# A change to a kernel

A Trainium2 kernel in raw Bass. Each change is traced through the code before it is run; then its result is given, and at the end why.

## The inputs

From the reference program:

~~~python
D_MODEL = 1024
BATCH = 1
SEQ = 256
DEPTH = 1
DEC_BATCH = 8
DEC_SEQ = 1
PAST_LEN = 2048
PAGE_SIZE = 128
GLA_HEADS = 4
GLA_DK_T = D_MODEL // 2
GLA_DV_T = D_MODEL
GLA_DK = GLA_DK_T // GLA_HEADS
GLA_DV = GLA_DV_T // GLA_HEADS
GK_RANK = 16
GATE_NORMALIZER = 16.0
GLA_CHUNK = 64
D_GMLP = D_MODEL
MIX_HEADS = 4
MIX_DH = D_GMLP // MIX_HEADS
MIX_CHUNK = 128
N_EXPERTS = 32
TOP_K = 4
D_FF = D_MODEL
SWIGLU_LIMIT = 7.0
SWIGLU_ALPHA = 1.702
MOE_BLOCK = 128
D_PLE = 256
EPS = 1e-6
SPLIT_SIZES = (GLA_DK_T, GLA_DK_T, GLA_DV_T, GLA_DV_T, GK_RANK, D_GMLP, D_GMLP, D_MODEL, D_MODEL)
N_IN = 2 * GLA_DK_T + 2 * GLA_DV_T + GK_RANK + 2 * D_GMLP + 2 * D_MODEL
kernel_name = 'gla_gmlp_moe_hybrid_step'
_drawn_inputs = setup_inputs
def setup_inputs(seed: int = 0) -> dict:
    key = jax.random.key(seed)
    ks = jax.random.split(key, 32)
    def nrm(k, shape, scale):
        return jax.random.normal(k, shape, jnp.float32) * scale
    return {
        'x_prompt': nrm(ks[0], (BATCH, SEQ, D_MODEL), 1.0),
        'x_sample': nrm(ks[1], (DEC_BATCH, DEC_SEQ, D_MODEL), 1.0),
        'state_gla': nrm(ks[2], (DEPTH, DEC_BATCH, GLA_HEADS, GLA_DK, GLA_DV), 0.5),
        'p_prompt': nrm(ks[3], (DEPTH, BATCH, SEQ, D_PLE), 1.0),
        'p_sample': nrm(ks[4], (DEPTH, DEC_BATCH, DEC_SEQ, D_PLE), 1.0),
        'norm1_g': 1.0 + nrm(ks[5], (DEPTH, D_MODEL), 0.05),
        'w_in': nrm(ks[6], (DEPTH, D_MODEL, N_IN), D_MODEL ** -0.5),
        'w_gk2': nrm(ks[7], (DEPTH, GK_RANK, GLA_DK_T), GK_RANK ** -0.5),
        'b_gk': nrm(ks[8], (DEPTH, GLA_DK_T), 0.1),
        'gla_norm_g': 1.0 + nrm(ks[9], (DEPTH, GLA_DV), 0.05),
        'v_norm_g': 1.0 + nrm(ks[10], (DEPTH, D_GMLP), 0.05),
        'v_norm_b': nrm(ks[11], (DEPTH, D_GMLP), 0.02),
        'w_sp': nrm(ks[12], (DEPTH, MIX_HEADS, MIX_CHUNK, MIX_CHUNK), MIX_CHUNK ** -0.5),
        'b_sp': 1.0 + nrm(ks[13], (DEPTH, MIX_HEADS, MIX_CHUNK), 0.1),
        'w_o': nrm(ks[14], (DEPTH, D_MODEL, D_MODEL), D_MODEL ** -0.5),
        'norm2_g': 1.0 + nrm(ks[15], (DEPTH, D_MODEL), 0.05),
        'w_router': nrm(ks[16], (DEPTH, D_MODEL, N_EXPERTS), D_MODEL ** -0.5),
        'b_router': nrm(ks[17], (DEPTH, N_EXPERTS), 0.01),
        'w_gate': nrm(ks[18], (DEPTH, N_EXPERTS, D_MODEL, D_FF), D_MODEL ** -0.5),
        'b_gate': nrm(ks[19], (DEPTH, N_EXPERTS, D_FF), 0.01),
        'w_up': nrm(ks[20], (DEPTH, N_EXPERTS, D_MODEL, D_FF), D_MODEL ** -0.5),
        'b_up': nrm(ks[21], (DEPTH, N_EXPERTS, D_FF), 0.01),
        'w_down': nrm(ks[22], (DEPTH, N_EXPERTS, D_FF, D_MODEL), D_FF ** -0.5),
        'b_down': nrm(ks[23], (DEPTH, N_EXPERTS, D_MODEL), 0.01),
        'norm3_g': 1.0 + nrm(ks[24], (DEPTH, D_MODEL), 0.05),
        'w_ple_gate': nrm(ks[25], (DEPTH, D_MODEL, D_MODEL), D_MODEL ** -0.5),
        'w_ple_proj': nrm(ks[26], (DEPTH, D_PLE, D_MODEL), D_PLE ** -0.5),
        'final_g': 1.0 + nrm(ks[27], (D_MODEL,), 0.05),
    }
def setup_inputs(seed=0):
    import zlib
    import numpy as np
    out = dict(_drawn_inputs(seed))
    spreads = {}
    factors = {'b_gate': 8.0, 'b_up': 8.0, 'b_down': 8.0, 'norm3_g': 7.173}
    for name, (base, spread) in spreads.items():
        noise = np.random.default_rng([zlib.crc32(name.encode()), seed]).standard_normal(out[name].shape)
        drawn = base * np.exp(spread * noise) if base else spread * noise
        out[name] = __import__('jax').numpy.asarray(drawn.astype(out[name].dtype))
    for name, factor in factors.items():
        out[name] = (out[name] * factor).astype(out[name].dtype)
    return out
~~~

## The kernel

This version passes the check below. Parts that the changes do not touch are left out, as marked.

~~~python
from contextlib import ExitStack
import numpy as np
import concourse.bass as bass
from concourse import mybir
F32 = mybir.dt.float32
I32 = mybir.dt.int32
U32 = mybir.dt.uint32
ALU = mybir.AluOpType
ACT = mybir.ActivationFunctionType
AX = mybir.AxisListType
P = 128
EPS = 1e-6
GLA_CHUNK = 64
TOP_K = 4
# ... lines 15 to 19 left out
FRONT_SLOTS = 6
# ... lines 21 to 24 left out
def hybrid_step(nc, x_prompt, x_sample, state_gla, p_prompt, p_sample, norm1_g, w_in, w_gk2, b_gk, gla_norm_g,
# ... lines 26 to 28 left out
    L, D = x_prompt.shape[1:]
    NS = x_sample.shape[0]
    T = L + NS
    NB = L // P
    KT = D // P
    H, DK, DV = state_gla.shape[2:]
    RANK = w_gk2.shape[1]
    E = w_gate.shape[1]
    MH = w_sp.shape[1]
    DP = p_prompt.shape[3]
    PK = DP // P
# ... lines 40 to 44 left out
    BLOCKS = [(b, P, b * P) for b in range(NB)] + [(NB, NS, L)]
# ... lines 46 to 54 left out
    NFRONT = len(ztiles) // 2
    ZBANKS = 4
# ... lines 57 to 65 stand in the diff
        [[("dS", c, 0), ("dS", c, 1)] for c in range(NCH)] + [[("o", b, 0), ("o", b, 1)] for b in range(NB)]
    for f in range(KT):
        plan += z("vg", f) + [("vT", KT - 1) if f == 0 else ("vgT", f - 1)] + between[f]
# ... lines 69 to 77 left out
    misc = [x for x in plan if x[0] != "z"]
    mpos = {x: n for n, x in enumerate(misc)}
    mby = ["scalar" if x[0] in ("gk", "xT", "pT", "kdT", "o", "so", "soT") or x == "gk" else "vector" for x in misc]
    ctx = ExitStack()
    with ctx:
        def sb(name, shape, dt=F32):
            return ctx.enter_context(nc.sbuf_tensor(name, shape, dt))
        def sem(name):
            return ctx.enter_context(nc.semaphore(name))
        bank = [ctx.enter_context(nc.psum_tensor(f"bank{i}", [P, 512], F32)) for i in range(8)]
# ... lines 88 to 97 left out
        ident = sb("ident", [P, P])
        ones = sb("ones", [P, P])
        two_eyes = sb("two_eyes", [P, CAP])
        before = sb("before", [P, P])
        upto = sb("upto", [P, P])
        vecT = sb("vecT", [P, 40])
        biasT = sb("biasT", [P, 2 * KT * E])
        iota_c = sb("iota_c", [P, P])
        iota_e = sb("iota_e", [P, E])
# ... lines 107 to 113 left out
        pT = sb("pT", [P, PK * T])
        g2row = sb("g2row", [P, D])
# ... lines 116 to 120 left out
        w00 = sb("w00", [NS, MH])
        dw = sb("dw", [NS, MH * NS])
# ... lines 123 to 125 left out
        by_k = [s.rearrange("p (k f) -> p k f", k=2) for s in slot]
        by_col = [s.rearrange("p (k f) -> p k f", k=KT) for s in slot]
        biasv = view(biasT, 0, 2, KT, E)
        rankv, wtsv = view(rank, 0, NB + 1, E + 1), view(wts, 0, NB + 1, E + 1)
        wrtv, pTv = view(wrt, 0, KT, E), view(pT, 0, PK, T)
# ... lines 131 to 136 left out
        x_tok = front_buffer(NB + 1, D)
# ... lines 138 to 152 left out
        WT = front_buffer(MH, P, late=True)
# ... lines 154 to 156 left out
        nT, acc = view(regA, 0, KT, T), view(regA, 0, KT, T)
        bias_rows = view(regB, 0, 2, D)
        o_tok, x2 = view(regB, 0, NB + 1, D), view(regB, 0, NB + 1, D)
        xn, vn, hgT = view(regC, 0, NB + 1, D), view(regC, 0, NB + 1, D), view(regC, 0, KT, T)
        mixT = view(regD, 0, KT, T)
        wgk, wgk2, gkT = view(regD, 0, KT, RANK), view(regD, P, H * DK), view(regD, P + H * DK, T)
        vrows, wsp = view(regD, 1024, P), view(regD, 1024 + P, MH, P)
        p_tok = view(sb("p_tok", [P, (NB + 1) * DP]), 0, NB + 1, DP)
        vngrow, vnbrow, bspT = view(regE, 0, D), view(regE, D, D), view(regE, 2 * D, H, T)
        junk = view(ring, at_junk, D)
# ... lines 167 to 170 left out
        pwT = view(regE, 0, KT, T)
# ... lines 172 to 177 left out
        xss, xrs = small_tile(NB + 1), small_tile(NB + 1)
# ... lines 179 to 182 left out
        hss, hrs = small_tile(2 * (NB + 1)), small_tile(NB + 1)
# ... lines 184 to 186 left out
        def route_tile(*shape):
            rt[0] += int(np.prod(shape))
            assert rt[0] <= (NB + 1) * D
            return view(regC, rt[0] - int(np.prod(shape)), *shape)
        lg = route_tile(NB + 1, E)
        m8, ew = route_tile(NB + 1, 8), route_tile(NB + 1, TOP_K)
        idx = route_tile(NB + 1, 8)
# ... lines 194 to 207 stand in the diff
        st_stored = [sem(f"st_stored{s}") for s in range(2)]
        sp_stored, vn_stored, y_stored = sem("sp_stored"), sem("vn_stored"), sem("y_stored")
        consts_ready = sem("consts_ready")
        pool_step, dve_step, act_step = sem("pool_step"), sem("dve_step"), sem("act_step")
        z_done, misc_done, chunk_used = sem("z_done"), sem("misc_done"), sem("chunk_used")
        z_free = {"scalar": sem("z_free_scalar"), "vector": sem("z_free_vector")}
        misc_free = {"scalar": sem("misc_free_scalar"), "vector": sem("misc_free_vector")}
        x_squares, x_scale_sum, x_root = sem("x_squares"), sem("x_scale_sum"), sem("x_root")
# ... lines 216 to 222 left out
        dw_ready, bsp_ready = sem("dw_ready"), sem("bsp_ready")
        kmask_ready, st_ready = sem("kmask_ready"), sem("st_ready")
# ... lines 225 to 235 stand in the diff
            sem(n) for n in ("gate_done", "gate_free", "gate_pre", "gate_act", "h3_ready"))
        ysq_ready, y_stat, y_sum, y_root, yrow_done = (
# ... lines 238 to 260 left out
        def freed(by, free, n):
            return free[by[n]], by[:n + 1].count(by[n])
        def zcount(tile):
            return zpos[tile] + 1
        def mcount(x):
            return mpos[x] + 1
        def zbank(tile):
            return bank[zpos[tile] % ZBANKS]
        def mbank(x):
            return bank[ZBANKS + mpos[x] % ZBANKS]
# ... lines 271 to 276 stand in the diff
            w = K3[c // 4][0]
            return w[0, e, (c % 4) * 2 * P:(c % 4 + 1) * 2 * P, :].rearrange("(k p) f -> p k f", p=P)
        def chained(eng, s, base=0):
            n = [0]
            def link(ins):
                ins.then_inc(s, 1)
                n[0] += 1
                eng.wait_ge(s, base + n[0])
            link.count = n
            return link
        block = ctx.enter_context(nc.Block())
        @block.sync
# ... lines 289 to 295 stand in the diff
                    sp.wait_ge(z_done, 2 * (n - FRONT_SLOTS + 1))
                w = w_o[0] if kind == "wo" else w_in[0]
                c0 = zcol[kind] + f * P
                sp.dma_start(by_col[n % FRONT_SLOTS], w[:, c0:c0 + 2 * P].rearrange("(k p) f -> p k f", p=P))\
                    .then_inc(slot_loaded[n % FRONT_SLOTS], 16)
            sp.wait_ge(z_done, 2 * (NFRONT - FRONT_SLOTS + 1))
            sp.dma_start(by_k[NFRONT % FRONT_SLOTS], w_ple_proj[0].rearrange("(k p) f -> p k f", p=P))\
                .then_inc(slot_loaded[NFRONT % FRONT_SLOTS], 16)
            def load(m):
                sp.dma_start(by_k[m % SLOTS], chunk_source(m // PER_EXPERT, m % PER_EXPERT))\
                    .then_inc(slot_loaded[m % SLOTS], 16)
            for m in range(SLOTS):
                if m == NFRONT % FRONT_SLOTS:
                    sp.wait_ge(pw_done, KT)
                elif m < FRONT_SLOTS:
                    sp.wait_ge(z_done, 2 * (max(range(m, NFRONT, FRONT_SLOTS)) + 1))
                elif m == FRONT_SLOTS:
                    sp.wait_ge(misc_done, mcount(("so", NS - 1)))
                    sp.wait_ge(sp_stored, 16)
                    sp.wait_ge(o_ready, 2)
                elif m == SLOTS - LATE_SLOTS:
                    sp.wait_ge(a_done, KT)
                    sp.wait_ge(st_stored[0], 16 * NS // 2)
                    sp.wait_ge(st_stored[1], 16 * NS // 2)
# ... lines 320 to 343 left out
            for b, rows, t0 in BLOCKS:
# ... lines 345 to 347 left out
                sp.dma_start(dst, x2[0:rows, b, :]).then_inc(y_stored, 16)
            sp.wait_ge(y_stored, 16 * len(BLOCKS))
        @block.gpsimd
        def _(pool):
# ... lines 352 to 366 left out
            pool.tensor_tensor(two_eyes[:, :], ident[:, 0:CAP], ident[:, CAP:P], ALU.add)
            link(pool.tensor_copy(attmask, upto[:, :]))
            link(pool.memset(attmask[0:GLA_CHUNK, GLA_CHUNK:P], 0.0))
            pool.iota(iota_c[:, :], [[0, 2], [1, CAP]], base=0, channel_multiplier=0, allow_small_or_imprecise_dtypes=True)
# ... lines 371 to 382 stand in the diff
                pool.tensor_tensor(vn[0:rows, b, :], vn[0:rows, b, :], vnbrow[0:rows, :], ALU.add)\
                    .then_inc(vn_ready, 1)
            pool.wait_ge(vn_ready, NB + 1)
            pool.dma_start(mix_v_sample[0, :, 0, :], vn[0:NS, NB, :]).then_inc(vn_stored, 16)
# ... lines 387 to 389 left out
            for b in range(NS):
# ... lines 391 to 393 left out
                if b + 2 < NS:
                    pool.wait_ge(st_stored[b % 2], 16 * (b // 2 + 1))
                    pool.wait_ge(misc_done, mcount(("so", b)))
# ... lines 397 to 400 left out
            pool.wait_ge(misc_done, mcount(("oT", KT - 1)))
            pool.memset(x2[:, NB, :], 0.0)
            pool.wait_ge(b_done, KT)
            pool.memset(SWT[1], 0.0)
            pool.wait_ge(z_done, zcount(("wo", KT - 1)))
# ... lines 406 to 411 stand in the diff
            pool.wait_ge(st_stored[1], 16 * NS // 2)
        @block.tensor
        def _(pe):
            mm = nc.tensor.matmul
            turn = nc.tensor.transpose
            def z_tile(kind, f):
                n = zpos[(kind, f)]
                if n >= ZBANKS:
                    pe.wait_ge(*freed(zby, z_free, n - ZBANKS))
                chunk, half = n // 2, n % 2
                s = chunk % FRONT_SLOTS
                if half == 0:
                    pe.wait_ge(slot_loaded[s], 16 * (chunk // FRONT_SLOTS + 1))
                if (kind, f) == ("k", 0):
                    pe.wait_ge(misc_free["vector"], mby[:mcount(("nT", KT - 1))].count("vector"))
# ... lines 427 to 433 left out
            def misc_step(x):
# ... lines 435 to 444 left out
                elif kind in ("nT", "xT"):
                    src = xn if kind == "nT" else x_tok
# ... lines 447 to 470 left out
                elif kind in ("vT", "vgT"):
                    tile = ("v" if kind == "vT" else "vg", f)
                    pe.wait_ge(*freed(zby, z_free, zpos[tile]))
                    src = t[f % 2 + (2 if kind == "vgT" else 0)]
                    for b, rows, t0 in BLOCKS:
                        ins = turn(out[0:rows, b * P:(b + 1) * P], src[:, t0:t0 + rows], ident[:, :])
                elif kind == "kdT":
                    pe.wait_ge(gla_in_ready, 1)
                    b, rows, t0 = BLOCKS[f]
                    src = kdT if f < NB else kT
                    for h in range(H):
                        ins = turn(out[0:rows, h * DK:(h + 1) * DK], src[:, h, t0:t0 + rows], ident[:, :])
                elif kind == "att":
                    t0 = f * P
# ... lines 485 to 496 left out
                elif kind == "o":
# ... lines 498 to 500 left out
                    for h in (2 * i, 2 * i + 1):
# ... lines 502 to 504 left out
                        for c in (2 * b, 2 * b + 1):
                            if c > 0:
                                r0, t0 = c * GLA_CHUNK % P, c * GLA_CHUNK
# ... lines 508 to 522 left out
                elif kind == "soT":
                    if f == 0:
                        pe.wait_ge(*freed(mby, misc_free, mpos[("so", NS - 1)]))
                    for j in range(4):
                        ins = turn(out[0:NS, j * P:(j + 1) * P], oST[:, 4 * f + j, :], ident[:, :])
                elif kind == "mix":
                    if f == 0:
                        pe.wait_ge(vn_ready, NB + 1)
                        pe.wait_ge(dw_ready, 1)
# ... lines 532 to 536 left out
                elif kind == "oT":
                    pe.wait_ge(o_ready, 2)
                    for b, rows, t0 in BLOCKS:
                        ins = turn(out[:, t0:t0 + rows], o_tok[0:rows, b, f * P:(f + 1) * P], ident[0:rows, 0:rows])
                ins.then_inc(misc_done, 1)
            for x in plan:
                if x[0] == "z":
# ... lines 544 to 562 stand in the diff
                        f = i * HALF + j
                        ins = turn(bank[2 + 2 * b + i][0:rows, j * P:(j + 1) * P], hTv[:, f, t0:t0 + rows], ident[:, :])
                    ins.then_inc(hrow_done, 1)
            pe.wait_ge(hg_ready, KT)
# ... lines 567 to 584 stand in the diff
                    for n in range(2):
                        for i in range(2):
                            ins = mm(bank[banks[n]][i * CAP:(i + 1) * CAP, :], lhs[:, k + i, :],
# ... lines 588 to 605 left out
            def scatter(ps, n, parity):
                pe.wait_ge(ps.y_ready, n + 1)
                for f in range(KT):
                    if f >= 4:
                        pe.wait_ge(ps.added, n * KT + f - 3)
                    mm(bank[4 + f % 4][:, 0:T], y_rows[:, f * P:(f + 1) * P], SWT[parity][:, :],
                       start=True, stop=True).then_inc(ps.scattered, 1)
            def main_chunks(u, i, c0, c1):
# ... lines 614 to 625 stand in the diff
                    j = i * UNROLL + u
                    pe.wait_ge(main.xe_ready, j + 1)
# ... lines 628 to 690 left out
        def _(dve):
            v = nc.vector
            link = chained(dve, dve_step)
            def vec(row, rows=P):
                return vecT[0:rows, row:row + 1]
            def empty(x):
                assert mby[mpos[x]] == "vector"
                return misc_free["vector"]
            dve.wait_ge(misc_done, mcount("vec"))
            v.tensor_copy(vecT[:, 0:40], mbank("vec")[:, 0:40]).then_inc(empty("vec"), 1)
            dve.wait_ge(misc_free["vector"], 1)
            dve.wait_ge(x_squares, NB + 1)
            for b, rows, _ in BLOCKS:
                ins = v.tensor_scalar(xrs[0:rows, b:b + 1], xss[0:rows, b:b + 1], 1.0 / D, EPS, ALU.mult, ALU.add)
            ins.then_inc(x_scale_sum, 1)
            dve.wait_ge(x_root, 1)
# ... lines 707 to 709 left out
            for b, rows, _ in BLOCKS:
                ins = v.tensor_scalar(xn[0:rows, b, :], x_tok[0:rows, b, :], xrs[0:rows, b:b + 1], None, ALU.mult)
            ins.then_inc(xn_ready, 1)
            for f in range(KT):
# ... lines 714 to 729 stand in the diff
                ins.then_inc(empty(("la", h)), 1)
            dve.wait_ge(*freed(mby, misc_free, mpos[("la", H - 1)]))
# ... lines 732 to 739 left out
            for h in range(H):
                bh = bT[:, h, 0:L].rearrange("p (c s) -> p c s", c=NCH)
                ins = v.tensor_tensor(kdT[:, h, 0:L].rearrange("p (c s) -> p c s", c=NCH),
# ... lines 743 to 748 stand in the diff
                v.tensor_copy(decay[:, h, :], e1[:, h, GLA_CHUNK - 1:L:GLA_CHUNK])
            v.tensor_copy(sdecay, e1[:, :, L:T])
            v.scalar_tensor_tensor(qT[:, :, 0:L], qT[:, :, 0:L], float(DK) ** -0.5, e1[:, :, 0:L], ALU.mult, ALU.mult)
# ... lines 752 to 754 left out
            v.tensor_tensor(kdT[:, :, 0:L], kdT[:, :, 0:L], kT[:, :, 0:L], ALU.mult).then_inc(gla_in_ready, 1)
            dve.wait_ge(gla_in_ready, 1)
            def rows_from(kind, f, out):
                x = (kind, f)
                dve.wait_ge(misc_done, mcount(x))
                v.tensor_copy(out[:, 0:NB, f * P:(f + 1) * P],
                              mbank(x)[:, 0:NB * P].rearrange("p (b f) -> p b f", b=NB))
                v.tensor_copy(out[0:NS, NB, f * P:(f + 1) * P], mbank(x)[0:NS, NB * P:(NB + 1) * P])\
                    .then_inc(empty(x), 1)
            def att_step(b):
                x = ("att", b)
                dve.wait_ge(misc_done, mcount(x))
                for h in range(H):
                    ins = v.copy_predicated(att[:, b, h, :], attmask.bitcast(I32), mbank(x)[:, h * P:(h + 1) * P])
                ins.then_inc(empty(x), 1)
                dve.wait_ge(*freed(mby, misc_free, mpos[x]))
                dve.sem_inc(att_ready, 1)
# ... lines 772 to 854 left out
            for x in misc:
                if mby[mpos[x]] == "vector" or x in (("soT", 1),):
# ... lines 857 to 871 left out
                    elif kind == "mix":
                        if at[0] == 0:
                            dve.wait_ge(bsp_ready, 1)
# ... lines 875 to 883 left out
            for f in range(KT):
                dve.wait_ge(z_done, zcount(("wo", f)))
                if f == 0:
                    dve.wait_ge(*freed(mby, misc_free, mpos[("xT", KT - 1)]))
                v.tensor_tensor(hTv[:, f, :], hTv[:, f, :], zbank(("wo", f))[:, 0:T], ALU.add).then_inc(h_ready, 1)
                dve.wait_ge(h_ready, f + 1)
                v.tensor_scalar(hgT[:, f, :], hTv[:, f, :], vec(KT + f), None, ALU.mult).then_inc(hg_ready, 1)
                dve.sem_inc(z_free["vector"], 1)
            dve.wait_ge(h_squares, 2 * (NB + 1))
            for b, rows, _ in BLOCKS:
                ins = v.tensor_tensor(hrs[0:rows, b:b + 1], hss[0:rows, 2 * b:2 * b + 1], hss[0:rows, 2 * b + 1:2 * b + 2],
                                      ALU.add)
            link(ins)
            for b, rows, _ in BLOCKS:
# ... lines 898 to 911 stand in the diff
                ins = v.max(m8[0:rows, b, :], lg[0:rows, b, :])
            link(ins)
            for b, rows, _ in BLOCKS:
                v.tensor_scalar(negm[0:rows, b:b + 1], m8[0:rows, b, 0:1], -1.0, None, ALU.mult).then_inc(top_ready, 1)
            for b, rows, _ in BLOCKS:
                ins = v.max_index(idx[0:rows, b, :].bitcast(U32), m8[0:rows, b, :], lg[0:rows, b, :])
            link(ins)
# ... lines 919 to 924 stand in the diff
            link(ins)
            for b, rows, _ in BLOCKS:
                ins = v.tensor_scalar(ew[0:rows, b, :], ew[0:rows, b, :], esum[0:rows, b:b + 1], None, ALU.mult)
# ... lines 928 to 944 stand in the diff
                if offset is None:
                    at_rank = lambda b: rankv[:, b, col]
# ... lines 947 to 958 left out
            def rows_out(ps, item, chunks, b):
                dve.wait_ge(ps.used, through(ps, item, chunks))
                v.tensor_copy(rows_sb[:, 512:1024], bank[b][:, :]).then_inc(ps.rows_vector, 1)
# ... lines 962 to 972 left out
            def up_step(ps, item, col):
# ... lines 974 to 976 left out
                v.scalar_tensor_tensor(gs, us, 1.0, sg, ALU.add, ALU.mult).then_inc(ps.mid_ready, 1)
            def add_y(ps, n):
                for f in range(KT):
                    dve.wait_ge(ps.scattered, n * KT + f + 1)
                    v.tensor_tensor(acc[:, f, :], acc[:, f, :], bank[4 + f % 4][:, 0:T], ALU.add)\
                        .then_inc(ps.added, 1)
# ... lines 983 to 996 stand in the diff
            link(v.tensor_tensor_scan(nov_end, ones[:, 0:E], nov, 0.0, ALU.mult, ALU.add))
            ends = nov_end.unsqueeze(1).to_broadcast([P, MAX_OV, E])
            link(v.tensor_tensor(ovt, ends, iota_c[:, 0:MAX_OV].unsqueeze(2).to_broadcast([P, MAX_OV, E]), ALU.is_le))
# ... lines 1000 to 1072 left out
        def _(act):
            a = nc.scalar.activation
            link = chained(act, act_step)
            for i, (x, n) in enumerate(((norm1_g[0], KT), (norm2_g[0], KT), (norm3_g[0], KT), (final_g, KT),
                                        (b_gk[0], H), (gla_norm_g[0], DV // P))):
                if i == 0:
                    act.wait_ge(pool_step, 1)
                r0 = [0, KT, 2 * KT, 3 * KT, 4 * KT, 4 * KT + H][i]
# ... lines 1081 to 1086 stand in the diff
            for b, rows, t0 in BLOCKS:
                src = p_prompt[0, 0, t0:t0 + rows, :] if b < NB else p_sample[0, :, 0, :]
                act.dma_start(p_tok[0:rows, b, :], src).then_inc(ld_p, 16)
            for m, x in enumerate((b_gate, b_up)):
                act.dma_start(bias_rows[0:E, m, :], x[0]).then_inc(ld_bias, 16)
            act.dma_start(vngrow, v_norm_g.to_broadcast([P, D])).then_inc(ld_rows, 16)
            act.dma_start(vnbrow, v_norm_b.to_broadcast([P, D])).then_inc(ld_rows, 16)
            act.dma_start(bspT[:, :, 0:P], b_sp.to_broadcast([P, MH, P])).then_inc(ld_rows, 16)
# ... lines 1095 to 1110 stand in the diff
                act.wait_ge(z_done, zcount(tile))
                if kind in ("k", "q"):
                    a((kT if kind == "k" else qT)[:, f, :], p, ACT.Copy).then_inc(free, 1)
                elif kind == "v":
                    if f >= 2:
                        act.wait_ge(misc_done, mcount(("vT", f - 2)))
                    a(t[f % 2], p, ACT.Copy).then_inc(free, 1)
                elif kind == "vg":
                    if f >= 2:
                        act.wait_ge(misc_done, mcount(("vgT", f - 2)))
                    a(t[2 + f % 2], p, ACT.Gelu).then_inc(free, 1)
                elif kind in ("u", "gb"):
                    if f >= 2:
                        act.wait_ge(b_done, f - 1)
                    else:
                        act.wait_ge(misc_done, mcount(("vT" if kind == "u" else "vgT", KT - 1)))
# ... lines 1127 to 1142 left out
            def misc_out(x):
# ... lines 1144 to 1160 left out
                elif kind == "o":
# ... lines 1162 to 1164 left out
                    for h in (2 * i, 2 * i + 1):
                        a(ojunk[h % 2], o_tok[:, b, h * DV:(h + 1) * DV], ACT.Square,
                          accum_out=oss[:, b * H + h:b * H + h + 1]).then_inc(o_squares, 1)
# ... lines 1168 to 1172 left out
                elif kind == "soT":
                    a(o_tok[0:NS, NB, f * 512:(f + 1) * 512], p[0:NS, :], ACT.Copy).then_inc(free, 1)
                    if f == 1:
                        act.wait_ge(*freed(mby, misc_free, mpos[x]))
                        for h in range(H):
                            ins = a(ojunk[h][0:NS, :], o_tok[0:NS, NB, h * DV:(h + 1) * DV], ACT.Square,
                                    accum_out=oss[0:NS, NB * H + h:NB * H + h + 1])
                        ins.then_inc(o_squares, 1)
                        act.wait_ge(o_sum, 2)
                        a(ors[0:NS, NB * H:], ors[0:NS, NB * H:], ACT.Sqrt).then_inc(o_root, 1)
            for x in plan:
# ... lines 1184 to 1188 left out
                if x == ("z", "q", 0):
                    act.wait_ge(abs_ready, 1)
                    link(a(e1, e1, ACT.Exp, scale=-1.0))
                    a(e1, e1, ACT.Ln, bias=1.0).then_inc(la_ready, 1)
                if x == ("z", "v", 0):
                    act.wait_ge(cum_ready, 1)
                    a(e1, bT, ACT.Exp, scale=1.0 / GATE_NORMALIZER).then_inc(decays_ready, 1)
                    a(keT[:, :, 0:L], bT[:, :, 0:L], ACT.Exp, scale=-1.0 / GATE_NORMALIZER).then_inc(decays_ready, 1)
                    act.wait_ge(back_ready, 1)
                    a(kdT[:, :, 0:L], kdT[:, :, 0:L], ACT.Exp, scale=1.0 / GATE_NORMALIZER).then_inc(decays_ready, 1)
                if x == ("z", "u", 0):
                    act.wait_ge(vn_var, 1)
                    for b, rows, _ in BLOCKS:
                        ins = a(vrs[0:rows, b:b + 1], vrs[0:rows, b:b + 1], ACT.Sqrt)
# ... lines 1203 to 1211 stand in the diff
                    if b > 0:
                        act.wait_ge(h_squares, 2 * b + i - 1)
                    a(hjunk[(2 * b + i) % 2][0:rows, :], bank[2 + 2 * b + i][0:rows, :], ACT.Square,
                      accum_out=hss[0:rows, 2 * b + i:2 * b + i + 1]).then_inc(h_squares, 1)
            act.wait_ge(h_sum, 1)
# ... lines 1217 to 1226 stand in the diff
                a(SWT[parity], bank[1][:, 0:T], ACT.Copy).then_inc(ps.xe_ready, 1)
            def rows_out(ps, item, chunks, b):
                base = PER_EXPERT if ps is extra else 0
                act.wait_ge(ps.used, item * PER_EXPERT + (chunks + base))
                a(rows_sb[:, 0:512], bank[b][:, :], ACT.Copy).then_inc(ps.rows_scalar, 1)
            def sigmoid(ps, item):
                act.wait_ge(ps.g_ready, item + 1)
                a(sg, gs, ACT.Sigmoid, scale=ALPHA).then_inc(ps.sig_ready, 1)
# ... lines 1235 to 1240 left out
            act.wait_ge(wT_done, 1)
            link(a(SWT[1][0:E, :], bank[0][0:E, 0:T], ACT.Copy))
            act.wait_ge(ld_bdown, 16)
            act.sem_inc(main.y_ready, 1)
# ... lines 1245 to 1306 left out
~~~

## The check

Each version is built for the chip and then run in the instruction-level simulator with its race detector on. The run must end, and the outputs must be finite and agree with the reference within bounds. A version can fail by a data race, a semaphore race, a deadlock, NaN or inf, wrong values, a read of memory that it has not written, or a refusal by the build. The simulator fills memory that was never written with NaN and refuses most reads of bytes that still belong to an earlier tile.

## Change 1, to the kernel above

~~~diff
--- before.py
+++ after.py
@@ -57,9 +57,9 @@
     zby = ["vector" if kind in ("r", "wo") else "scalar" for kind, _ in ztiles]
     def z(kind, *fs):
         return [("z", kind, f) for f in fs]
-    plan = ["vec"] + [("nT", f) for f in range(KT)] + ["gk"] + [("xT", f) for f in range(KT)] + \
-        [("bias", 0), ("bias", 1)] + [("pT", k) for k in range(PK)] + ["wsp"] + z("k", *range(H)) + \
-        [("la", h) for h in range(H)] + z("q", *range(H)) + z("v", 0)
+    plan = ["vec"] + [("nT", f) for f in range(KT)] + ["gk"] + z("k", *range(H)) + [("la", h) for h in range(H)] + \
+        z("q", *range(H)) + [("xT", f) for f in range(KT)] + [("bias", 0), ("bias", 1)] + \
+        [("pT", k) for k in range(PK)] + ["wsp"] + z("v", 0)
     for f in range(1, KT):
         plan += z("v", f) + [("vT", f - 1)]
     between = [[("kdT", 0), ("kdT", 1), ("kdT", 2)], [("att", 0), ("att", 1)]] + \
@@ -194,14 +194,15 @@
         idx_f = route_tile(NB + 1, TOP_K)
         esum = route_tile(NB + 1)
         negm = route_tile(NB + 1)
-        hit = route_tile(TOP_K, E)
+        hit = route_tile(NB + 1, TOP_K, E)
         selm = route_tile(NB + 1, E)
         cnt, nov, nov_end = sb("cnt", [P, E])[:], sb("nov", [P, E])[:], sb("nov_end", [P, E])[:]
         ovt = view(regE, (KT + 2) * T, MAX_OV, E)
         sqT, n3T, y3T = view(regC, 0, KT, T), view(regD, 0, KT, T), view(regA, 0, KT, T)
         gt = [view(regC, (KT + i) * T, T) for i in range(3)]
         rb = view(regE, KT * T, T)
-        ld_x, ld_vec, ld_gk, ld_bias, ld_p = sem("ld_x"), sem("ld_vec"), sem("ld_gk"), sem("ld_bias"), sem("ld_p")
+        ld_x = [sem(f"ld_x{b}") for b in range(NB + 1)]
+        ld_vec, ld_gk, ld_bias, ld_p = sem("ld_vec"), sem("ld_gk"), sem("ld_bias"), sem("ld_p")
         ld_wsp, ld_rows, ld_router = sem("ld_wsp"), sem("ld_rows"), sem("ld_router")
         slot_loaded = [sem(f"slot_loaded{s}") for s in range(SLOTS)]
         st_loaded = [sem(f"st_loaded{s}") for s in range(2)]
@@ -225,11 +226,11 @@
         b_done, a_done = sem("b_done"), sem("a_done")
         r_sig = sem("r_sig")
         h_ready, hg_ready, hrow_done, router_done = sem("h_ready"), sem("hg_ready"), sem("hrow_done"), sem("router_done")
-        h_squares, h_sum, h_root = sem("h_squares"), sem("h_sum"), sem("h_root")
+        h_squares, h_sum, h_root, hrs_ready = sem("h_squares"), sem("h_sum"), sem("h_root"), sem("hrs_ready")
         top_ready, top_exp, sel_ready, rank_done = sem("top_ready"), sem("top_exp"), sem("sel_ready"), sem("rank_done")
         zeros_ready, x2_ready, table_ready = sem("zeros_ready"), sem("x2_ready"), sem("table_ready")
         pw_done, pw_ready = sem("pw_done"), sem("pw_ready")
-        ld_bdown, wT_done = sem("ld_bdown"), sem("wT_done")
+        ld_bdown, wT_done, wts_ready, x2_scaled = sem("ld_bdown"), sem("wT_done"), sem("wts_ready"), sem("x2_scaled")
         h2_ready, sq_ready, rms_done, rms_sum, rms_root = (
             sem(n) for n in ("h2_ready", "sq_ready", "rms_done", "rms_sum", "rms_root"))
         gate_done, gate_free, gate_pre, gate_act, h3_ready = (
@@ -271,6 +272,8 @@
         FRONT_LOADS = [len(range(s, NFRONT + 1, FRONT_SLOTS)) for s in range(FRONT_SLOTS)] + [0] * (SLOTS - FRONT_SLOTS)
         def expert_loads(m):
             return 16 * (FRONT_LOADS[m % SLOTS] + m // SLOTS + 1)
+        RANKS = (NB + 1) * E
+        PW_EARLY = 5
         LAST = E * PER_EXPERT
         K3 = [(w_gate, "gate"), (w_up, "up"), (w_down, "down")]
         def chunk_source(e, c):
@@ -289,7 +292,9 @@
         def _(sp):
             for b, rows, t0 in BLOCKS:
                 src = x_prompt[0, t0:t0 + rows, :] if b < NB else x_sample[:, 0, :]
-                sp.dma_start(x_tok[0:rows, b, :], src).then_inc(ld_x, 16)
+                sp.dma_start(x_tok[0:rows, b, :], src).then_inc(ld_x[b], 16)
+            sp.wait_ge(ld_vec, 16 * 6)
+            sp.wait_ge(ld_gk, 32)
             for n in range(NFRONT):
                 kind, f = ztiles[2 * n]
                 if n >= FRONT_SLOTS:
@@ -371,12 +376,12 @@
             link(pool.iota(iota_e[:, :], [[1, E]], base=0, channel_multiplier=0, allow_small_or_imprecise_dtypes=True))
             pool.memset(rank[:, :], -1.0)
             pool.memset(wts[:, :], 0.0).then_inc(consts_ready, 1)
+            pool.wait_ge(ld_rows, 16 * 3)
+            link(pool.tensor_copy(bspT[:, :, P:2 * P], bspT[:, :, 0:P]))
+            pool.tensor_copy(bspT[:, :, L:T], bspT[:, :, 0:1].to_broadcast([P, H, NS])).then_inc(bsp_ready, 1)
             for b in range(2):
                 pool.dma_start(st[:, b, :].rearrange("p (h v) -> p h v", h=H),
                                state_gla[0, b].rearrange("h k v -> k h v")).then_inc(st_loaded[b], 16)
-            pool.wait_ge(ld_rows, 16 * 3)
-            link(pool.tensor_copy(bspT[:, :, P:2 * P], bspT[:, :, 0:P]))
-            pool.tensor_copy(bspT[:, :, L:T], bspT[:, :, 0:1].to_broadcast([P, H, NS])).then_inc(bsp_ready, 1)
             for b, rows, _ in BLOCKS:
                 pool.wait_ge(vn_scaled, b + 1)
                 link(pool.tensor_tensor(vn[0:rows, b, :], vn[0:rows, b, :], vngrow[0:rows, :], ALU.mult))
@@ -406,6 +411,9 @@
             pool.memset(y_rows, 0.0).then_inc(zeros_ready, 1)
             pool.wait_ge(zeros_ready, 1)
             pool.dma_start(y_rows[0:E, :], b_down[0]).then_inc(ld_bdown, 16)
+            for b in range(NB):
+                pool.wait_ge(x2_scaled, b + 1)
+                pool.tensor_tensor(x2[:, b, :], x2[:, b, :], g2row[:, :], ALU.mult).then_inc(x2_ready, 1)
             pool.wait_ge(vn_stored, 16)
             pool.wait_ge(sp_stored, 16)
             pool.wait_ge(st_stored[0], 16 * NS // 2)
@@ -544,19 +552,16 @@
                     z_tile(*x[1:])
                 else:
                     misc_step(x)
-            for n in range(len(misc) - ZBANKS, len(misc)):
-                pe.wait_ge(*freed(mby, misc_free, n))
-            s_pw = NFRONT % FRONT_SLOTS
-            pe.wait_ge(slot_loaded[s_pw], 16 * FRONT_LOADS[s_pw])
-            for f in range(KT):
-                if f >= 4:
-                    pe.wait_ge(pw_ready, f - 3)
+            def pw_tile(f):
+                if f > 0:
+                    pe.wait_ge(pw_ready, f)
                 for k in range(PK):
-                    ins = mm(bank[4 + f % 4][:, 0:T], by_k[s_pw][:, k, f * P:(f + 1) * P], pTv[:, k, :],
+                    ins = mm(bank[0][:, 0:T], by_k[s_pw][:, k, f * P:(f + 1) * P], pTv[:, k, :],
                              start=(k == 0), stop=(k == PK - 1))
                 ins.then_inc(pw_done, 1)
             pe.wait_ge(h_ready, KT)
-            pe.wait_ge(pw_ready, KT)
+            for n in range(len(misc) - ZBANKS, len(misc)):
+                pe.wait_ge(*freed(mby, misc_free, n))
             for b, rows, t0 in BLOCKS:
                 for i in range(2):
                     for j in range(HALF):
@@ -567,18 +572,24 @@
             pe.wait_ge(ld_router, 48)
             for b, rows, t0 in BLOCKS:
                 for k in range(KT):
-                    ins = mm(bank[0][0:rows, b * E:(b + 1) * E], hgT[:, k, t0:t0 + rows], wrtv[:, k, :],
+                    ins = mm(bank[1][0:rows, b * E:(b + 1) * E], hgT[:, k, t0:t0 + rows], wrtv[:, k, :],
                              start=(k == 0), stop=(k == KT - 1))
             ins.then_inc(router_done, 1)
+            s_pw = NFRONT % FRONT_SLOTS
+            pe.wait_ge(slot_loaded[s_pw], 16 * FRONT_LOADS[s_pw])
+            for f in range(PW_EARLY):
+                pw_tile(f)
             pe.wait_ge(sel_ready, 1)
             for b in range(NB + 1):
                 for c in range(b + 1):
-                    mm(bank[1][:, b * E:(b + 1) * E], (before if c == b else ones)[:, :], selm[:, c, :],
+                    mm(bank[1][:, RANKS + b * E:RANKS + (b + 1) * E], (before if c == b else ones)[:, :], selm[:, c, :],
                        start=(c == 0), stop=(c == b))
             for c in range(NB + 1):
-                ins = mm(bank[1][:, (NB + 1) * E:(NB + 2) * E], ones[:, :], selm[:, c, :],
+                ins = mm(bank[1][:, RANKS + (NB + 1) * E:RANKS + (NB + 2) * E], ones[:, :], selm[:, c, :],
                          start=(c == 0), stop=(c == NB))
             ins.then_inc(rank_done, 1)
+            for f in range(PW_EARLY, KT):
+                pw_tile(f)
             def weights_step(ps, banks, lhs, chunks):
                 for s, loaded, value, k in chunks:
                     pe.wait_ge(loaded, value)
@@ -614,12 +625,14 @@
                 loads = 16 * UNROLL * PER_EXPERT // SLOTS
                 return [(r % SLOTS, slot_loaded[r % SLOTS], i * loads + expert_loads(r), 2 * (r % 4))
                         for r in range(u * PER_EXPERT + c0, u * PER_EXPERT + c1)]
-            pe.wait_ge(x2_ready, 1)
+            pe.wait_ge(pw_ready, KT)
             pe.wait_ge(zeros_ready, 1)
+            pe.wait_ge(wts_ready, 1)
             for b, rows, t0 in BLOCKS:
                 ins = turn(bank[0][0:E, t0:t0 + rows], wtsv[0:rows, b, 0:E], ident[0:rows, 0:rows])
             ins.then_inc(wT_done, 1)
             pe.sem_inc(extra.used, PER_EXPERT)
+            pe.wait_ge(x2_ready, NB + 1)
             gather(main, 0)
             with pe.Fori(0, ROUNDS) as i:
                 for u in range(UNROLL):
@@ -714,16 +727,6 @@
                 dve.wait_ge(misc_done, mcount(("nT", f)))
                 v.tensor_scalar(nT[:, f, :], mbank(("nT", f))[:, 0:T], vec(f), None, ALU.mult)\
                     .then_inc(empty(("nT", f)), 1)
-            for i in range(2):
-                dve.wait_ge(misc_done, mcount(("bias", i)))
-                v.tensor_copy(biasT[:, i * KT * E:(i + 1) * KT * E], mbank(("bias", i))[:, 0:KT * E])\
-                    .then_inc(empty(("bias", i)), 1)
-            dve.wait_ge(misc_done, mcount("wsp"))
-            v.tensor_tensor(WT, mbank("wsp")[:, 0:MH * P].rearrange("p (h t) -> p h t", h=MH),
-                            upto[:, :].unsqueeze(1).to_broadcast([P, MH, P]), ALU.mult).then_inc(empty("wsp"), 1)
-            for h in range(MH):
-                ins = v.tensor_scalar(dw[:, h * NS:(h + 1) * NS], ident[0:NS, 0:NS], w00[:, h:h + 1], None, ALU.mult)
-            ins.then_inc(dw_ready, 1)
             for h in range(H):
                 dve.wait_ge(misc_done, mcount(("la", h)))
                 ins = v.tensor_scalar(keT[:, h, :], mbank(("la", h))[:, 0:T], vec(32 + h), None, ALU.add)
@@ -743,6 +746,16 @@
                                       bh[:, :, GLA_CHUNK - 1:GLA_CHUNK].to_broadcast([P, NCH, GLA_CHUNK]), bh,
                                       ALU.subtract)
             ins.then_inc(back_ready, 1)
+            for i in range(2):
+                dve.wait_ge(misc_done, mcount(("bias", i)))
+                v.tensor_copy(biasT[:, i * KT * E:(i + 1) * KT * E], mbank(("bias", i))[:, 0:KT * E])\
+                    .then_inc(empty(("bias", i)), 1)
+            dve.wait_ge(misc_done, mcount("wsp"))
+            v.tensor_tensor(WT, mbank("wsp")[:, 0:MH * P].rearrange("p (h t) -> p h t", h=MH),
+                            upto[:, :].unsqueeze(1).to_broadcast([P, MH, P]), ALU.mult).then_inc(empty("wsp"), 1)
+            for h in range(MH):
+                ins = v.tensor_scalar(dw[:, h * NS:(h + 1) * NS], ident[0:NS, 0:NS], w00[:, h:h + 1], None, ALU.mult)
+            ins.then_inc(dw_ready, 1)
             dve.wait_ge(decays_ready, 3)
             dve.wait_ge(*freed(zby, z_free, zpos[("q", H - 1)]))
             for h in range(H):
@@ -898,14 +911,16 @@
                 ins = v.tensor_scalar(hrs[0:rows, b:b + 1], hrs[0:rows, b:b + 1], 1.0 / D, EPS, ALU.mult, ALU.add)
             ins.then_inc(h_sum, 1)
             v.memset(selm, 0.0)
+            dve.wait_ge(zeros_ready, 1)
             dve.wait_ge(h_root, 1)
             for b, rows, _ in BLOCKS:
                 ins = v.reciprocal(hrs[0:rows, b:b + 1], hrs[0:rows, b:b + 1])
-            link(ins)
+            ins.then_inc(hrs_ready, 1)
+            dve.wait_ge(hrs_ready, 1)
             dve.wait_ge(router_done, 1)
             dve.wait_ge(ld_router, 48)
             for b, rows, _ in BLOCKS:
-                ins = v.scalar_tensor_tensor(lg[0:rows, b, :], bank[0][0:rows, b * E:(b + 1) * E],
+                ins = v.scalar_tensor_tensor(lg[0:rows, b, :], bank[1][0:rows, b * E:(b + 1) * E],
                                              hrs[0:rows, b:b + 1], brrow[0:rows, :], ALU.mult, ALU.add)
             link(ins)
             for b, rows, _ in BLOCKS:
@@ -919,6 +934,15 @@
             for b, rows, _ in BLOCKS:
                 ins = v.tensor_copy(idx_f[0:rows, b, :], idx[0:rows, b, 0:TOP_K].bitcast(U32))
             link(ins)
+            for b, rows, _ in BLOCKS:
+                r = slice(0, rows)
+                ins = v.tensor_tensor(hit[r, b], iota_e[r, :].unsqueeze(1).to_broadcast([rows, TOP_K, E]),
+                                      idx_f[r, b, :].unsqueeze(2).to_broadcast([rows, TOP_K, E]), ALU.is_equal)
+            link(ins)
+            for b, rows, _ in BLOCKS:
+                r = slice(0, rows)
+                ins = v.tensor_reduce(selm[r, b, :], hit[r, b].rearrange("p k e -> p e k"), AX.X, ALU.add)
+            ins.then_inc(sel_ready, 1)
             dve.wait_ge(top_exp, NB + 1)
             for b, rows, _ in BLOCKS:
                 ins = v.reciprocal(esum[0:rows, b:b + 1], esum[0:rows, b:b + 1])
@@ -928,17 +952,21 @@
             link(ins)
             for b, rows, _ in BLOCKS:
                 r = slice(0, rows)
-                link(v.tensor_tensor(hit[r], iota_e[r, :].unsqueeze(1).to_broadcast([rows, TOP_K, E]),
-                                     idx_f[r, b, :].unsqueeze(2).to_broadcast([rows, TOP_K, E]), ALU.is_equal))
-                link(v.tensor_reduce(selm[r, b, :], hit[r].rearrange("p k e -> p e k"), AX.X, ALU.add))
-                link(v.tensor_tensor(hit[r], hit[r], ew[r, b, :].unsqueeze(2).to_broadcast([rows, TOP_K, E]), ALU.mult))
-                ins = v.tensor_reduce(wtsv[r, b, 0:E], hit[r].rearrange("p k e -> p e k"), AX.X, ALU.add)
-                link(ins)
-            dve.sem_inc(sel_ready, 1)
+                ins = v.tensor_tensor(hit[r, b], hit[r, b], ew[r, b, :].unsqueeze(2).to_broadcast([rows, TOP_K, E]),
+                                      ALU.mult)
+            link(ins)
+            for b, rows, _ in BLOCKS:
+                r = slice(0, rows)
+                ins = v.tensor_reduce(wtsv[r, b, 0:E], hit[r, b].rearrange("p k e -> p e k"), AX.X, ALU.add)
+            ins.then_inc(wts_ready, 1)
+            for c in (slice(0, 512), slice(512, 1024)):
+                ins = v.scalar_tensor_tensor(x2[0:NS, NB, c], bank[2 + 2 * NB + c.start // 512][0:NS, :], hrs[0:NS, NB:NB + 1],
+                                             g2row[0:NS, c], ALU.mult, ALU.mult)
+            ins.then_inc(x2_ready, 1)
             dve.wait_ge(rank_done, 1)
-            v.tensor_copy(cnt, bank[1][:, (NB + 1) * E:(NB + 2) * E])
+            v.tensor_copy(cnt, bank[1][:, RANKS + (NB + 1) * E:RANKS + (NB + 2) * E])
             placed = rankv[:, :, 0:E]
-            link(v.scalar_tensor_tensor(placed, bank[1][:, 0:(NB + 1) * E].rearrange("p (b e) -> p b e", b=NB + 1),
+            link(v.scalar_tensor_tensor(placed, bank[1][:, RANKS:RANKS + (NB + 1) * E].rearrange("p (b e) -> p b e", b=NB + 1),
                                         1.0, selm, ALU.add, ALU.mult))
             link(v.tensor_scalar(placed, placed, -1.0, None, ALU.add))
             def select(ps, item, col, w_col, offset=None):
@@ -983,14 +1011,6 @@
             STEPS = 4
             vlink = chained(dve, main.vector_step)
             select(main, 0, bass.ds(0, 1), bass.ds(0, 1))
-            for b, rows, _ in BLOCKS:
-                for i in range(2):
-                    c = slice(i * 512, (i + 1) * 512)
-                    if b == 0 and i == 0:
-                        dve.wait_ge(zeros_ready, 1)
-                    ins = v.scalar_tensor_tensor(x2[0:rows, b, c], bank[2 + 2 * b + i][0:rows, :], hrs[0:rows, b:b + 1],
-                                                 g2row[0:rows, c], ALU.mult, ALU.mult)
-            ins.then_inc(x2_ready, 1)
             link(v.tensor_scalar(nov, cnt, float(CAP), None, ALU.is_gt))
             for n in range(2, LEVELS + 1):
                 link(v.scalar_tensor_tensor(nov, cnt, float(n * CAP), nov, ALU.is_gt, ALU.add))
@@ -1081,6 +1101,16 @@
                 act.dma_start(vrows[r0:r0 + n, :], x.rearrange("(k p) -> k p", p=P)).then_inc(ld_vec, 16)
             act.dma_start(wgk, w_in[0][:, CGK:CGK + RANK].rearrange("(k p) n -> p k n", p=P)).then_inc(ld_gk, 16)
             act.dma_start(wgk2[0:RANK, :], w_gk2[0]).then_inc(ld_gk, 16)
+            for b, rows, _ in BLOCKS:
+                act.wait_ge(ld_x[b], 16)
+                if b > 0:
+                    act.wait_ge(x_squares, b)
+                a(junk[0:rows, :], x_tok[0:rows, b, :], ACT.Square, accum_out=xss[0:rows, b:b + 1])\
+                    .then_inc(x_squares, 1)
+            act.wait_ge(x_scale_sum, 1)
+            for b, rows, _ in BLOCKS:
+                ins = a(xrs[0:rows, b:b + 1], xrs[0:rows, b:b + 1], ACT.Sqrt)
+            ins.then_inc(x_root, 1)
             act.dma_start(w00[:, :], w_sp[0, :, 0, 0].unsqueeze(0).to_broadcast([NS, MH]),
                           allow_slow_non_contiguous=True).then_inc(ld_wsp, 16)
             act.dma_start(wsp, w_sp[0].rearrange("h t s -> t h s")).then_inc(ld_wsp, 16)
@@ -1095,16 +1125,6 @@
             act.dma_start(g2row[:, :], norm2_g.to_broadcast([P, D])).then_inc(ld_router, 16)
             act.dma_start(brrow[:, :], b_router.to_broadcast([P, E])).then_inc(ld_router, 16)
             act.dma_start(wrtv, w_router[0].rearrange("(k p) n -> p k n", p=P)).then_inc(ld_router, 16)
-            act.wait_ge(ld_x, 16 * len(BLOCKS))
-            for b, rows, _ in BLOCKS:
-                if b > 0:
-                    act.wait_ge(x_squares, b)
-                a(junk[0:rows, :], x_tok[0:rows, b, :], ACT.Square, accum_out=xss[0:rows, b:b + 1])\
-                    .then_inc(x_squares, 1)
-            act.wait_ge(x_scale_sum, 1)
-            for b, rows, _ in BLOCKS:
-                ins = a(xrs[0:rows, b:b + 1], xrs[0:rows, b:b + 1], ACT.Sqrt)
-            ins.then_inc(x_root, 1)
             def z_out(kind, f):
                 tile = (kind, f)
                 p, free = zbank(tile)[:, 0:T], z_free["scalar"]
@@ -1203,9 +1223,9 @@
                     ins.then_inc(vn_root, 1)
                     act.wait_ge(o_sum, 1)
                     a(ors[:, 0:NB * H], ors[:, 0:NB * H], ACT.Sqrt).then_inc(o_root, 1)
-            for f in range(KT):
+            def pw_out(f):
                 act.wait_ge(pw_done, f + 1)
-                a(pwT[:, f, :], bank[4 + f % 4][:, 0:T], ACT.Copy).then_inc(pw_ready, 1)
+                a(pwT[:, f, :], bank[0][:, 0:T], ACT.Copy).then_inc(pw_ready, 1)
             for b, rows, _ in BLOCKS:
                 for i in range(2):
                     act.wait_ge(hrow_done, 2 * b + i + 1)
@@ -1217,10 +1237,18 @@
             for b, rows, _ in BLOCKS:
                 ins = a(hrs[0:rows, b:b + 1], hrs[0:rows, b:b + 1], ACT.Sqrt)
             ins.then_inc(h_root, 1)
+            act.wait_ge(hrs_ready, 1)
+            for b in range(NB):
+                for i in range(2):
+                    ins = a(x2[:, b, i * 512:(i + 1) * 512], bank[2 + 2 * b + i][:, :], ACT.Copy, scale=hrs[:, b:b + 1])
+                ins.then_inc(x2_scaled, 1)
+            pw_out(0)
             for b, rows, _ in BLOCKS:
                 act.wait_ge(top_ready, b + 1)
                 a(ew[0:rows, b, :], m8[0:rows, b, 0:TOP_K], ACT.Exp, bias=negm[0:rows, b:b + 1],
                   accum_out=esum[0:rows, b:b + 1]).then_inc(top_exp, 1)
+            for f in range(1, KT):
+                pw_out(f)
             def gathered_out(ps, item, parity):
                 act.wait_ge(ps.gathered, item + 1)
                 a(xe, bank[7][:, 0:EC].rearrange("p (f c) -> p f c", f=KT), ACT.Copy)
~~~

### Trace

1. The diff, in order.
 - `plan`: the gate chain ("k", "la", "q") moves ahead of xT, bias, pT and wsp, which renumbers the misc banks.
 - `hit` grows from [4, 32] to [3, 4, 32] in regC.
 - `ld_x` becomes one semaphore per block.
 - New semaphores: `hrs_ready`, `wts_ready`, `x2_scaled`. New constants: `RANKS` = 96, `PW_EARLY` = 5.
 - SP waits for `ld_vec` and `ld_gk` before its front loads.
 - Pool: the bspT copies precede the st loads, and x2 blocks 0 and 1 are now multiplied by g2row on Pool.
 - PE: pw tiles go through bank 0, the router through bank 1 columns 0:96, ranks through bank 1 columns 96:224. The x2 wait moves and becomes 3.
 - DVE: bias, wsp and dw come later, selection and weights are split, and x2 is done only for block NB.
 - ACT: the x squares come earlier, x2 blocks 0 and 1 are scaled, and pw_out interleaves with the Exp.

2. Does the new plan agree with the consumers? Misc order is vec 0, nT 1..8, gk 9, la 10..13, xT 14..21, bias 22..23, pT 24..25, wsp 26. DVE takes vec, nT, la, then bias and wsp after `back_ready`, which is the vector subsequence in order. ACT takes gk, xT, pT through the plan loop. wsp at 26 shares a bank with bias 0 at 22, freed by DVE. DVE reaches bias after the la work, which needs the ACT step at `("z", "q", 0)`, and that needs only `abs_ready`. At v0 ACT needs `cum_ready` and `back_ready`, both raised before bias. No cycle shows.

3. Early x squares: `act.wait_ge(ld_x[b], 16)` covers each block, and `x_squares` reaches 3. DVE first takes "vec", fed by DMAs that ACT issued before these waits. `x_root` then follows all three loads, so readers of xn are covered. SP's two added waits are on 6 and 2 loads that ACT issues beforehand: 96 and 32 are reachable.

4. Size of hit: 3·4·32 = 384 elements in place of 128. The printed route tiles sum to 96+24+12+24+12+3+3+384+96 = 654. The start of `rt` is not printed; a start past hgT at 8·264 = 2112 gives 2766, within the 3072 of the assert. The three gt views begin there too, but belong to the tail.

5. Bank 1: router groups write columns 0:96 and close. DVE reads them into lg, later raises `sel_ready`, and only then does PE write columns 96:224. Rank groups run one after another, so the bits cleared by a start belong to closed groups. DVE reads counts after `rank_done`, before `select`. No two engines meet in the bank.

6. Bank 0 and the pw ping-pong: `pw_tile(0)` follows `h_ready` = 8, so the wo tile is consumed. Tile 1 waits `pw_ready` 1, raised by `pw_out(0)` after the x2 scaling. Tile 2 waits 2, raised after the Exps, which need `top_ready` from the router and not from pw. Tile 4 waits 4, tile 5 follows the ranks, tile 7 waits 7. DVE raises `sel_ready` before waiting `top_exp`. Then `pe.wait_ge(pw_ready, KT)` guards the turn of the weights into bank 0. SP's `pw_done` 8 is reached. This closes.

7. PSUM banks 2 to 7: for x2, ACT reads 2..5 (2+2b+i, b = 0, 1) and DVE reads 6 and 7. `gather(main, 0)` follows `x2_ready` 3, namely one from DVE and two from Pool, each of the latter after `x2_scaled`. The wait equals the total, so every increment must have arrived.

8. Block NB of x2: Pool memsets x2[:, NB], and DVE now overwrites rows 0:8. The added `dve.wait_ge(zeros_ready, 1)` follows a later Pool memset. Before that increment Pool waits for `z_done` of the last wo, raised well before; no loop.

9. Does Pool have g2row when it reads it? The write is `act.dma_start(g2row[:, :], norm2_g.to_broadcast([P, D])).then_inc(ld_router, 16)`. The new read is `pool.tensor_tensor(x2[:, b, :], x2[:, b, :], g2row[:, :], ALU.mult)`, whose only new wait is `pool.wait_ge(x2_scaled, b + 1)`. Formerly DVE alone read g2row, after `dve.wait_ge(ld_router, 48)`.

10. Following the chain of `x2_scaled` backwards for b = 0: ACT waits `hrs_ready`; DVE raises that on the reciprocals, after `zeros_ready` and `h_root` but before `dve.wait_ge(router_done, 1)` and `dve.wait_ge(ld_router, 48)`. `h_root` comes from ACT after `h_sum`, from DVE after `h_squares`, from ACT after `hrow_done`. PE raises `hrow_done` before its own `pe.wait_ge(ld_router, 48)`, which stands ahead of the router matmuls. So both printed waits on `ld_router` lie off this chain. For b = 1 it is the same, since ACT takes both blocks before `pw_out(0)`.

11. Could another edge supply it? Pool's printed waits before that are, besides those of `link`, `ld_rows`, `vn_scaled`, `vn_ready`, st, `misc_done`, `b_done`, `z_done` and `zeros_ready`. None carries `ld_router`. ACT issued the DMA itself much earlier, yet issue is not completion: the Trainium skill's page "DMA: Bandwidth & Descriptors" says that only the full semaphore increment shows the data has landed. The g2row DMA follows the ld_rows DMAs on ACT, and the same page says completion is not FIFO per issuing engine. Some Pool and ACT lines are left out; no printed line joins the two.

12. The other new reads: hrs as ACT's scale is guarded by `hrs_ready`; DVE's g2row read for block NB follows its `ld_router` wait; wtsv reaches PE after `wts_ready`; hit is written before its second use through `link`. Pool's operands are SBUF only, so the multiply is legal there.

13. Ranking: the banks, counts and waits of the reordering close, and no cycle appears. The remaining fault is Pool's read of g2row against the ACT-issued DMA that writes it, unordered on any schedule. In time the load very likely lands first, so values would probably be right, but a race detector judges the missing order. The forecast is a data race on g2row.

Verdict before the run: it fails with a data race (chance of passing: 13 in 100).

### Result

The version failed with a data race.

~~~text
RaceCondition: Single-core race (core 0)
READ(g2row) without proper synchronization with prior op WRITE(g2row) that updates ld_router to 16, but this READ only waited on ld_router >= 0. The prior op is SDMA packets on HWDGE queue of Activation (qActDynamicHW) engines 0,1,2,3,4,5,6,7,8,9,10,11,12,13,14,15 (#18 on engine 0).
Prior Instruction I-4287 : ACT DMACopy out=[dt.float32@g2row_set:[[1024, 128], [1, 1024]]] in=[dt.float32@in_norm2_g_dram_set:[[0, 128], [1, 1024]]] queue=qActDynamicHW mode=Copy oob_is_err=True cce_op=AluOpType.bypass single_packet=False ant_dge_precooked=True  update:S[ld_router]+=16
Current Instruction I-726 :  PL TensorTensor wait:S[x2_scaled]>=1 out=[dt.float32@regB_set:[[3072, 128], [1, 1024]]] in=[dt.float32@regB_set:[[3072, 128], [1, 1024]], dt.float32@g2row_set:[[1024, 128], [1, 1024]]] op=AluOpType.mult  update:S[x2_ready]++1
~~~

## Trying a fix

Steps 9 to 11 found this fault. I-726 is Pool's multiply, waiting only `x2_scaled` >= 1; I-4287 is ACT's `g2row` load, which adds 16 to `ld_router`. Pool needs the full 48, since three loads share that semaphore. No other printed new read lacks its wait.

~~~diff
--- before.py
+++ after.py
@@ -412,4 +412,5 @@
             pool.wait_ge(zeros_ready, 1)
             pool.dma_start(y_rows[0:E, :], b_down[0]).then_inc(ld_bdown, 16)
+            pool.wait_ge(ld_router, 48)
             for b in range(NB):
                 pool.wait_ge(x2_scaled, b + 1)
~~~

At 48 all three `ld_router` loads, `g2row` included, have landed before either Pool multiply. ACT issues them before its plan loop, and PE and DVE already wait for 48, so the count is reachable and no cycle is added. Pool keeps its multiplies and the total of 3 on `x2_ready`. The remaining risk is a second fault that the race hid, in a reused region or a left-out line; a pass is likelier. Chance of passing: 80 in 100.

The patched version passed the check.

The patched version passed, so the run confirms that the wait orders the `g2row` load before both Pool multiplies and that 48 is reachable without a deadlock; it was not run on a chip. The patch cures the fault and keeps every part of the change. It gives up only a little freedom: Pool now also waits for the `brrow` and `wrtv` loads that share `ld_router`. No other printed place needs mending.

## Why change 1 failed

The rule is on the Trainium skill's page "DMA: Bandwidth & Descriptors": data has landed only once the full semaphore increment has arrived, so ACT's having issued both the load and the scaling orders nothing. Before the change DVE alone read g2row, after `dve.wait_ge(ld_router, 48)`. On a chip the order is missing too; ACT issues the load long before the read, so stale data is unlikely there, but neither version was run on a chip.

The trace in hindsight. Steps 9 to 11 decided it: the new reader of g2row, the chain behind `x2_scaled` traced back past both `ld_router` waits, and issue order refused as completion order. The recounts hold: 654 route elements, 2766 below 3072, rank columns 96 to 224, and an `x2_ready` total of 3. Step 2 rested on left-out lines for `cum_ready`, step 4 for the start of `rt`, and step 11 for part of Pool's waits. The patched version passed, so the doubts about bank 1, bank 0, the plan order and the size of `hit` end without a failure in the simulator.

To carry over. When a computation moves to another engine, list every operand it reads, constants included, and find on the new engine a wait, or a chain of semaphores, that carries each operand's load; a wait on the partial result does not bring the other engine's DMA waits unless they precede the increment that it waits for.
